# A change to a kernel

A Trainium2 kernel in Tile. Each change is traced through the code before it is run; then its result is given, and at the end why.

## The inputs

From the reference program:

~~~python
D_MODEL = 2048
BATCH = 1
SEQ = 256
DEPTH = 1
N_META = 16
POOL_WIDTH = D_MODEL // 2
POOL_WINDOWS = (2, 4, 8, 16)
N_POOL_GROUPS = len(POOL_WINDOWS)
POOL_GROUP_DIM = POOL_WIDTH // N_POOL_GROUPS
CONV_WIDTH = D_MODEL // 2
CONV_KERNEL = 31
D_FF = 4 * D_MODEL
IN_COLS = POOL_WIDTH + 2 * CONV_WIDTH + 2 * D_MODEL
RMS_EPS = 1e-6
LN_EPS = 1e-5
kernel_name = "hybrid_pool_conformer_gated_block"
_drawn_inputs = setup_inputs
def setup_inputs(seed: int = 0) -> dict:
    key = jax.random.key(seed)
    ks = jax.random.split(key, 24)
    f32 = jnp.float32
    n = lambda k, shape, s: jax.random.normal(k, shape, f32) * s
    gain = lambda k, shape: 1.0 + 0.05 * jax.random.normal(k, shape, f32)
    return {
        "x": jax.random.normal(ks[0], (BATCH, SEQ, D_MODEL), f32),
        "meta": n(ks[1], (N_META, D_MODEL), 1.0),
        "g_pre_mix": gain(ks[2], (DEPTH, D_MODEL)),
        "w_in": n(ks[3], (DEPTH, D_MODEL, IN_COLS), D_MODEL ** -0.5),
        "w_pool_grp": n(ks[4], (DEPTH, N_POOL_GROUPS, POOL_GROUP_DIM, POOL_GROUP_DIM), POOL_GROUP_DIM ** -0.5),
        "pool_scale": gain(ks[5], (DEPTH, POOL_WIDTH)),
        "w_pool_out": n(ks[6], (DEPTH, POOL_WIDTH, D_MODEL), POOL_WIDTH ** -0.5),
        "w_dw": n(ks[7], (DEPTH, CONV_KERNEL, CONV_WIDTH), CONV_KERNEL ** -0.5),
        "b_dw": n(ks[8], (DEPTH, CONV_WIDTH), 0.02),
        "conv_ln_g": gain(ks[9], (DEPTH, CONV_WIDTH)),
        "conv_ln_b": n(ks[10], (DEPTH, CONV_WIDTH), 0.02),
        "w_conv_out": n(ks[11], (DEPTH, CONV_WIDTH, D_MODEL), CONV_WIDTH ** -0.5),
        "w_o": n(ks[12], (DEPTH, D_MODEL, D_MODEL), D_MODEL ** -0.5),
        "g_post_mix": gain(ks[13], (DEPTH, D_MODEL)),
        "g_pre_mlp": gain(ks[14], (DEPTH, D_MODEL)),
        "w_up": n(ks[15], (DEPTH, D_MODEL, D_FF), D_MODEL ** -0.5),
        "w_down": n(ks[16], (DEPTH, D_FF, D_MODEL), D_FF ** -0.5),
        "g_post_mlp": gain(ks[17], (DEPTH, D_MODEL)),
    }
def setup_inputs(seed=0):
    import zlib
    import numpy as np
    out = dict(_drawn_inputs(seed))
    spreads = {}
    factors = {'b_dw': 3.682, 'conv_ln_b': 6.905}
    for name, (base, spread) in spreads.items():
        noise = np.random.default_rng([zlib.crc32(name.encode()), seed]).standard_normal(out[name].shape)
        drawn = base * np.exp(spread * noise) if base else spread * noise
        out[name] = __import__('jax').numpy.asarray(drawn.astype(out[name].dtype))
    for name, factor in factors.items():
        out[name] = (out[name] * factor).astype(out[name].dtype)
    return out
~~~

## The kernel

This version passes the check below. Parts that the changes do not touch are left out, as marked.

~~~python
from contextlib import ExitStack
import concourse.bass as bass
import concourse.tile as tile
from concourse import mybir
from concourse.masks import make_identity
from concourse._compat import with_exitstack
F32 = mybir.dt.float32
F32R = mybir.dt.float32r
AF = mybir.ActivationFunctionType
ALU = mybir.AluOpType
PSUM = bass.MemoryType.PSUM
P = 128
CK = 4
CW = 512
RMS_EPS = 1e-6
LN_EPS = 1e-5
@with_exitstack
def hybrid_block(ctx: ExitStack, tc: tile.TileContext, ins: dict, out: bass.AP):
    nc = tc.nc
    x = ins["x"][0]
    meta = ins["meta"]
    T, D = x.shape
    M = meta.shape[0]
    L = M + T
    NT = T // P
    KD = D // P
    w_in = ins["w_in"][0]
    w_grp = ins["w_pool_grp"][0]
    NG, GD, _ = w_grp.shape
    w_pool_out = ins["w_pool_out"][0]
    w_conv_out = ins["w_conv_out"][0]
    w_o = ins["w_o"][0]
    w_up = ins["w_up"][0]
    w_down = ins["w_down"][0]
    w_dw = ins["w_dw"][0]
    TAPS, CC = w_dw.shape
    PW = NG * GD
    KP = PW // P
    KC = CC // P
    FF = w_up.shape[1]
    PAD = TAPS - 1 - M
    assert PAD >= 0 and KP == KC == 8
    const = ctx.enter_context(tc.tile_pool(name="const", bufs=1))
    big = ctx.enter_context(tc.tile_pool(name="big", bufs=1))
    raws = ctx.enter_context(tc.tile_pool(name="raws", bufs=3))
    parts = ctx.enter_context(tc.tile_pool(name="parts", bufs=3))
    tmp = ctx.enter_context(tc.tile_pool(name="tmp", bufs=2))
    psA = ctx.enter_context(tc.tile_pool(name="psA", bufs=6, space=PSUM))
    psB = ctx.enter_context(tc.tile_pool(name="psB", bufs=2, space=PSUM))
    def f32(ap):
        return ap.bitcast(F32)
    def acc_tile(name):
        return psA.tile([P, CW], F32, tag="acc", name=name)
    def misc_tile(name):
# ... lines 55 to 70 stand in the diff
                 .rearrange("(k p) c -> p k c", p=P), shape) for kc in range(0, nk, ck)]
    NB = D // CW
    NP = FF // D
    G0 = PW + 2 * CC
    HALF = (2 * CK, CW // 2)
    HW_ = CW // 2
    stream = []
    for h in range(CC // HW_):
        for c0 in (PW, PW + CC):
            stream += columns(w_in, 0, KD, c0 + h * HW_, HALF)
    for h in range(PW // HW_):
        stream += columns(w_in, 0, KD, h * HW_, HALF)
    for h in range(2 * D // HW_):
        stream += columns(w_in, 0, KD, G0 + h * HW_, HALF)
    stream.append((w_grp.rearrange("g (k p) c -> p (g k) c", p=P), (NG * GD // P, GD)))
    for w, nk in ((w_pool_out, KP), (w_conv_out, KC)):
        for h in range(D // HW_):
# ... lines 88 to 93 stand in the diff
        for n in range(NB):
            stream += columns(w_down, i * KD, KD, n * CW)
    FIRST = KD // HALF[0]
    opened = []
    at = {"n": 0}
    def open_chunk():
# ... lines 100 to 109 stand in the diff
        for i in range(loads):
            sl = slice(i * rows // loads, (i + 1) * rows // loads)
            nc.sync.dma_start(raw[:, sl, :], src[:, sl, :])
        def piece(i):
            def f():
                sl = slice(i * k, (i + 1) * k)
                nc.scalar.copy(hi[:, sl, :], raw[:, sl, :])
                nc.vector.tensor_sub(lo[:, sl, :], raw[:, sl, :], f32(hi[:, sl, :]))
            return f
        opened.append((hi, lo, [piece(i) for i in range(pieces)]))
    def split_pieces(c):
        while opened[c][2]:
            opened[c][2].pop(0)()
    def fetch(ahead=2):
        for c in range(ahead + 1):
            if c == len(opened) and at["n"] < len(stream):
# ... lines 126 to 131 stand in the diff
    ones = const.tile([P, P], F32, name="ones")
    nc.gpsimd.memset(ones, 1.0)
    warm = const.tile([P, 1], F32, name="warm")
    def warm_up(func):
        nc.scalar.activation(warm, ones[:, 0:1], func)
    x_in = big.tile([P, NT, D], F32, tag="k8", bufs=2, name="x_in")
    m_in = big.tile([M, D], F32, tag="a", name="m_in")
    xv = x.rearrange("(t p) d -> p t d", p=P)
    XB = D // CW
    cols, n_cols = {}, 0
    for name in ("g_pre_mix", "pool_scale", "b_dw", "conv_ln_g", "conv_ln_b", "g_pre_mlp"):
        cols[name] = n_cols
        n_cols += ins[name].shape[1] // P
    vecs = const.tile([P, n_cols], F32, name="vecs")
    def load_rows(queue, *names):
        rows = const.tile([48, P], F32, name=f"rows_{names[0]}")
        n = 0
        for name in names:
            v = ins[name][0].rearrange("(k p) -> k p", p=P)
            queue.dma_start(rows[n:n + v.shape[0], :], v)
            n += v.shape[0]
        return rows, n, names[0]
    def rows_to_columns(rows, n, name):
        pv = misc_tile(f"pv_{name}")
        nc.tensor.transpose(pv[:, :n], rows[:n, :], ident[:n, :n])
        nc.vector.tensor_copy(vecs[:, cols[name]:cols[name] + n], pv[:, :n])
    def col(name, k):
        return vecs[:, cols[name] + k:cols[name] + k + 1]
    def load_x(b):
        sl = slice(b * CW, (b + 1) * CW)
        nc.sync.dma_start(x_in[:, :, sl], xv[:, :, sl])
    pre_rows = load_rows(nc.scalar, "g_pre_mix")
    nc.scalar.dma_start(m_in, meta)
    for b in range(XB):
        load_x(b)
        if b % 2 == 0:
            open_chunk()
    other_rows = load_rows(nc.gpsimd, "pool_scale", "b_dw", "conv_ln_g", "conv_ln_b", "g_pre_mlp")
    taps_in = big.tile([TAPS, CC], F32, tag="c", name="taps_in")
    nc.gpsimd.dma_start(taps_in, w_dw)
# ... lines 172 to 177 stand in the diff
        pt = acc_tile(f"xt_{k}")
        sl = slice(k * P, (k + 1) * P)
        nc.tensor.transpose(pt[:, 0:M], m_in[:, sl], ident[:M, :M])
        for t in range(NT):
            nc.tensor.transpose(pt[:, M + t * P:M + (t + 1) * P], x_in[:, t, sl], ident)
        nc.scalar.activation(u[:, k, 0, :], pt[:, :L], AF.Copy, scale=col("g_pre_mix", k))
        nc.vector.scalar_tensor_tensor(
            u[:, k, 1, :], pt[:, :L], col("g_pre_mix", k), f32(u[:, k, 0, :]),
            op0=ALU.mult, op1=ALU.subtract)
    def sq_tile(b, t):
        sl = slice(b * CW, (b + 1) * CW)
        junk = tmp.tile([P, CW], F32, tag="junk", bufs=1, name=f"sqx_{b}_{t}")
        src, n = (x_in[:, t, sl], P) if t < NT else (m_in[:, sl], M)
        nc.scalar.activation(junk[:n, :], src, AF.Square, accum_out=ssq[:n, t, b:b + 1])
    def newton(r, q, var):
        nc.vector.tensor_mul(q, r, r)
        nc.vector.tensor_mul(q, q, var)
        nc.vector.tensor_scalar(q, q, -0.5, 1.5, op0=ALU.mult, op1=ALU.add)
        nc.vector.tensor_mul(r, r, q)
    rb = const.tile([P, L], F32, name="rb")
    sc = {}
    def scale_roots():
        tot = tmp.tile([P, NT + 1], F32, tag="tot", name="tot0")
        nc.vector.reduce_sum(tot, ssq, axis=mybir.AxisListType.X)
# ... lines 202 to 207 stand in the diff
        for t in range(NT + 1):
            n = P if t < NT else M
            dg = tmp.tile([P, P], F32, tag="diag", bufs=3, name=f"diag_{t}")
            nc.vector.tensor_scalar_mul(dg[:n, :n], ident[:n, :n], r[:n, t:t + 1])
            sc["diag"].append(dg)
    def scale_rows():
        pb = misc_tile("pb")
        for t, lo_, n in [(NT, 0, M)] + [(t, M + t * P, P) for t in range(NT)]:
            nc.tensor.matmul(pb[:, lo_:lo_ + n], ones[:n, :], sc["diag"][t][:n, :n],
                             start=True, stop=True)
        nc.vector.tensor_copy(rb, pb[:, :L])
    def mm3(acc, hi, lo, act, k, cs, first, last):
        off = act.shape[3] - acc.shape[1]
        for n, (w, a) in enumerate(((hi, 0), (hi, 1), (lo, 0))):
            nc.tensor.matmul(acc, w[:, k[0], cs], act[:, k[1], a, off:],
                             start=first and n == 0, stop=last and n == 2)
    def mm2(acc, hi, lo, act, k, cs, first, last, ts=slice(0, T), begin=None):
        off = act.shape[3] - T
        ta = slice(off + ts.start, off + ts.stop)
        def high():
            nc.tensor.matmul(acc.rearrange("p (a t) -> p a t", a=2)[:, :, ts], hi[:, k[0], cs],
                             act[:, k[1], :, ta], start=first if begin is None else begin,
                             stop=last)
        def low():
            nc.tensor.matmul(acc[:, ts], lo[:, k[0], cs], act[:, k[1], 0, ta],
                             start=False, stop=False)
        for f in (low, high) if last else (high, low):
            f()
    def acc_tiles(name, n=CW // P):
        return [acc_tile(f"acc_{name}_{j}") for j in range(n)]
    def project(act, nk, evac, name, mm=mm2, width=CW, shape=HALF, fill=0.0):
        ck, cw = shape
        accs = [acc[:, :width] for acc in acc_tiles(name, cw // P)]
        for kc in range(nk // ck):
            hi, lo = fetch()
            for j, acc in enumerate(accs):
                for k in range(ck):
# ... lines 245 to 252 stand in the diff
        s = tmp.tile([P, T], F32, tag="sum", name=f"sum_{name}")
# ... lines 254 to 275 stand in the diff
        gv.append(v)
    def evac_g(j0):
        def f(j, acc):
# ... lines 279 to 287 stand in the diff
            c = first["split"] // HALF[0]
            if c == at["n"]:
                open_chunk()
            opened[c][2].pop(0)()
            first["split"] += 1
    first = {"split": 0}
    accs = [acc[:, :L] for acc in acc_tiles("v0", HW_ // P)]
    squares = [(b, t) for b in range(XB) for t in range(NT + 1)]
    LEAD = 3
    for k in range(-LEAD, KD):
        if k + LEAD < KD:
            x_tile(k + LEAD)
# ... lines 300 to 332 stand in the diff
        def f(j, acc):
# ... lines 334 to 340 stand in the diff
        return (sums[:, g * GK:KP, :], sums[:, KP + (g - 1) * GK:, :])[g % 2]
    def pool_items(g):
        w = 1 << g
        src = level(g - 1)[:, GK:, :] if g else z
        dst = level(g)
        lo_ = 2 * w - 1
        q0 = g * GK
        box = {}
        def add(q):
            def f():
                nc.vector.tensor_add(dst[:, q:q + GK, lo_:], src[:, q:q + GK, lo_:],
                                     src[:, q:q + GK, lo_ - w:L - w])
            return f
        def diff():
            box["dm"] = dm = tmp.tile([P, GK, T], F32, tag="junk", bufs=1, name=f"dm_{g}")
# ... lines 356 to 366 stand in the diff
    def sum_items(key, dst, src):
        def add4():
            nc.vector.tensor_add(dst()[:, 0:4, :], src()[:, 0:4, :], src()[:, 4:8, :])
        def add2():
            nc.vector.tensor_add(dst()[:, 0:2, :], dst()[:, 0:2, :], dst()[:, 2:4, :])
            nc.vector.tensor_add(dst()[:, 0, :], dst()[:, 0, :], dst()[:, 1, :])
        def across():
            ln[key] = ps = misc_tile(f"cs_{key}")
            nc.tensor.matmul(ps[:, :T], ones, dst()[:, 0, :], start=True, stop=True)
        return [(1.1, add4), (1.0, add2), LATER, (0, across)]
    def ln_start():
        ln["sq"] = big.tile([P, KC, T], F32, tag="a", name="sq")
    def ln_mean():
        ln["mean"] = mean = tmp.tile([P, T], F32, tag="v", bufs=5, name="mean")
        nc.vector.tensor_scalar_mul(mean, ln["m"][:, :T], 1.0 / CC)
    QW = 4
    def wide(ap):
        return ap[:, None, :].broadcast_to([P, QW, T])
    def ln_center(q):
# ... lines 386 to 418 stand in the diff
        for j in range(GK):
            q = g * GK + j
            acc = acc_tile(f"acc_grp_{q}")[:, :T]
# ... lines 422 to 430 stand in the diff
    def ln_items(q0):
        c = conv["c"][:, q0:q0 + QW, :]
# ... lines 433 to 459 stand in the diff
    def evac_conv(j0):
        def f(j, acc):
            s = tmp.tile([P, T], F32, tag="sum", name=f"conv_{j0 + j}")
            nc.vector.tensor_mul(s, acc, sg[1][:, j0 + j, :])
            nc.vector.tensor_add(s, s, sg[0][:, j0 + j, :])
            split(m, j0 + j, s)
# ... lines 466 to 474 stand in the diff
                                 start=kk == 0 and n == 0, stop=kk == nk - 1 and n == 2)
    def project_t(act, nk, evac, name):
        accs = acc_tiles(name, NT)
        for kc in range(nk // CK):
            hi, lo = fetch()
            for t, acc in enumerate(accs):
                block_t(acc, hi, lo, act, kc, nk, t)
                if kc == nk // CK - 1:
                    evac(t, acc)
    def project_t_but_two(act, nk, accs):
        n = nk // CK
        for kc in range(n - 2):
# ... lines 487 to 493 stand in the diff
    h1 = big.tile([P, NT, D], F32, tag="k8", bufs=2, name="h1")
    nc.gpsimd.dma_start(h1, xv)
    g_mix = big.tile([P, D], F32, tag="c", name="g_mix")
    nc.gpsimd.dma_start(g_mix, ins["g_post_mix"].broadcast_to([P, D]))
    g_mlp = big.tile([P, D], F32, tag="a", name="g_mlp")
    nc.gpsimd.dma_start(g_mlp, ins["g_post_mlp"].broadcast_to([P, D]))
    og = big.tile([P, NT, D], F32, tag="k8", bufs=2, name="og")
    class Norm:
        def __init__(self, name):
            self.ssq = const.tile([P, NT, NB], F32, name=f"ssq_{name}")
            self.v, self.q, self.r = (const.tile([P, NT, 1], F32, name=f"{n}_{name}")
                                      for n in "vqr")
        def start(self, t):
            nc.vector.reduce_sum(self.v[:, t], self.ssq[:, t, :NB - 1], axis=mybir.AxisListType.X)
            nc.vector.tensor_scalar(self.v[:, t], self.v[:, t], 1.0 / D, RMS_EPS,
                                    op0=ALU.mult, op1=ALU.add)
        def steps(self, t, times=None):
            v, q, r = self.v[:, t], self.q[:, t], self.r[:, t]
            def root():
                nc.vector.scalar_tensor_tensor(v, self.ssq[:, t, NB - 1:], 1.0 / D, v,
                                               op0=ALU.mult, op1=ALU.add)
                nc.scalar.activation(q, v, AF.Sqrt)
            def newton1():
                nc.vector.reciprocal(r, q)
                nc.vector.scalar_tensor_tensor(q, r, v, r, op0=ALU.mult, op1=ALU.mult)
            def newton2():
                nc.vector.tensor_scalar(q, q, -0.5, 1.5, op0=ALU.mult, op1=ALU.add)
            def newton3():
                if times is None:
                    nc.vector.tensor_mul(r, r, q)
                else:
                    nc.vector.scalar_tensor_tensor(r, r, times, q, op0=ALU.mult, op1=ALU.mult)
            return root, newton1, newton2, newton3
        def finish(self, t, times=None):
            for f in self.steps(t, times):
                f()
    norm1 = Norm("mix")
    norm3 = Norm("mlp")
    def square_of(src, norm, t, n, scale=1.0):
        junk = tmp.tile([P, CW], F32, tag="junk", bufs=1, name=f"sq_{norm}_{n}_{t}")
        nc.scalar.activation(junk, src, AF.Square, scale=scale, accum_out=norm[:, t, n:n + 1])
    def block(n):
        return slice(n * CW, (n + 1) * CW)
    def evac_o(n):
        def f(t, acc):
            square_of(acc, norm1.ssq, t, n)
            nc.vector.tensor_mul(og[:, t, block(n)], acc, g_mix[:, block(n)])
            if n == NB - 2:
                norm1.start(t)
        return f
    def residual(t, n):
        nc.vector.scalar_tensor_tensor(
            h1[:, t, block(n)], og[:, t, block(n)], norm1.r[:, t], h1[:, t, block(n)],
            op0=ALU.mult, op1=ALU.add)
    def m_of(k):
        return m[:, k, :, :]
# ... lines 550 to 574 stand in the diff
        def f(j, acc):
            s = halves(acc, f"up_{j0 + j}")
# ... lines 577 to 636 stand in the diff
            square_of(h1[:, t, block(n)], ssq2, t, n)
        return f
    def scale2():
# ... lines 640 to 646 stand in the diff
        sl = block(n)
        def f(t, acc):
            if i == 0:
                nc.vector.tensor_copy(F[:, t, sl], acc)
                return
            nc.vector.tensor_add(F[:, t, sl], F[:, t, sl], acc)
            if i < NP - 1:
                return
            square_of(F[:, t, sl], norm3.ssq, t, n, scale=r2[:, t:t + 1])
            nc.vector.tensor_mul(F[:, t, sl], F[:, t, sl], g_mlp[:, sl])
            if n == NB - 2:
                norm3.start(t)
            if n == NB - 1:
                norm3.finish(t, r2[:, t:t + 1])
                for q, (b0, b1) in enumerate(((0, 2), (2, 3), (3, 4))):
                    sl_ = slice(b0 * CW, b1 * CW)
                    nc.vector.scalar_tensor_tensor(
                        F[:, t, sl_], F[:, t, sl_], norm3.r[:, t], h1[:, t, sl_],
                        op0=ALU.mult, op1=ALU.add)
                    (nc.sync, nc.scalar)[q % 2].dma_start(ov[:, t, sl_], F[:, t, sl_])
        return f
    for i in range(NP):
        for h in range(1 if i == 0 else 0, NB):
            project(u2, KD, evac_up(h * CW // P), f"up{i}{h}", shape=(CK, CW), fill=1.0)
        for n in range(NB):
            evac = evac_down(i, n)
            if i < NP - 1 or n < NB - 1:
                project_t(f_of, KD, evac, f"dn{i}{n}")
                continue
            last_f = acc_tiles("f_last", NT)
            two = project_t_but_two(f_of, KD, last_f)
            for t in range(NT):
                project_t_two(f_of, KD, last_f, two, t)
                evac(t, last_f[t])
_INS = ["x", "meta", "g_pre_mix", "w_in", "w_pool_grp", "pool_scale", "w_pool_out", "w_dw",
        "b_dw", "conv_ln_g", "conv_ln_b", "w_conv_out", "w_o", "g_post_mix", "g_pre_mlp",
        "w_up", "w_down", "g_post_mlp"]
def kernel(**inputs):
    import numpy as _np
    import concourse.bacc as _bacc
# ... lines 687 to 699 left out
~~~

## The check

Each version is built for the chip and then run in the instruction-level simulator with its race detector on. The run must end, and the outputs must be finite and agree with the reference within bounds. A version can fail by a data race, a semaphore race, a deadlock, NaN or inf, wrong values, a read of memory that it has not written, or a refusal by the build. The simulator fills memory that was never written with NaN and refuses most reads of bytes that still belong to an earlier tile. Tile gives a tile its slot at its first write; tiles of one tag take their slots in the order in which the code first writes them, while other ready work may be reordered; a deadlock over slots is found when the kernel is built.

## Change 1, to the kernel above

~~~diff
--- before.py
+++ after.py
@@ -55,16 +55,29 @@
         return psB.tile([P, CW], F32, tag="misc", name=name)
     ctx.enter_context(tc.manual_schedule())
     pending = []
+    late = []
     LATER = (0, None)
+    FETCH = (0, late)
+    credit = {"us": 0.0}
+    def flush(n=0):
+        while len(late) > n:
+            late.pop(0)()
     def drain(us=None):
-        while pending and (us is None or us > pending[0][0] / 2):
-            cost, f = pending.pop(0)
-            if f is not None:
+        credit["us"] += us or 0.0
+        while pending and (us is None or credit["us"] >= pending[0][0]):
+            cost, f = pending[0]
+            if f is late and late:
+                if us is not None:
+                    break
+                flush()
+            pending.pop(0)
+            if callable(f):
                 f()
                 if us is not None:
-                    us -= cost
-            elif us is not None:
-                return
+                    credit["us"] -= cost
+            elif f is None and us is not None:
+                break
+        credit["us"] = min(credit["us"], pending[0][0]) if pending else 0.0
     def columns(w, k0, nk, c0, shape=(CK, CW)):
         ck, cw = shape
         return [(w[(k0 + kc) * P:(k0 + kc + ck) * P, c0:c0 + cw]
@@ -88,6 +101,7 @@
             stream += columns(w, 0, nk, h * HW_, HALF)
     for n in range(NB):
         stream += columns(w_o, 0, KD, n * CW)
+    spare = {len(stream) + 1: "s0", len(stream) + 2: "s1"}
     for i in range(NP):
         for h in range(NB):
             stream += columns(w_up, 0, KD, i * D + h * CW)
@@ -100,10 +114,14 @@
         n = at["n"]
         at["n"] += 1
         src, (rows, width) = stream[n]
-        raw, hi, lo = (
-            pool.tile([P, CK * CW], dt, tag=tag, name=f"{tag}_{n}")
-            .rearrange("p (k c) -> p k c", k=rows)
-            for pool, tag, dt in ((raws, "raw", F32), (parts, "hi", F32R), (parts, "lo", F32R)))
+        raw = raws.tile([P, CK * CW], F32, tag="raw", name=f"raw_{n}")
+        if n in spare:
+            both = big.tile([P, 2, CK * CW], F32R, tag=spare[n], name=f"parts_{n}")
+            hi, lo = both[:, 0, :], both[:, 1, :]
+        else:
+            hi, lo = (parts.tile([P, CK * CW], F32R, tag=tag, name=f"{tag}_{n}")
+                      for tag in ("hi", "lo"))
+        raw, hi, lo = (t.rearrange("p (k c) -> p k c", k=rows) for t in (raw, hi, lo))
         pieces = rows if n < FIRST + 1 else 1
         k = rows // pieces
         loads = 4 if n < FIRST else 1
@@ -126,6 +144,7 @@
                 open_chunk()
             if c < len(opened):
                 split_pieces(c)
+        flush()
         return opened.pop(0)[:2]
     ident = const.tile([P, P], F32, name="ident")
     make_identity(nc, ident)
@@ -172,6 +191,9 @@
     ssq = const.tile([P, NT + 1, XB], F32, name="ssq")
     nc.gpsimd.memset(ssq, 1.0)
     warm_up(AF.Sqrt)
+    idle = misc_tile("idle")
+    for _ in range(14):
+        nc.tensor.transpose(idle[:, :P], ident, ident)
     rows_to_columns(*pre_rows)
     u = big.tile([P, KD, 2, L], F32R, tag="um", name="u")
     def x_tile(k):
@@ -202,6 +224,7 @@
         nc.vector.tensor_scalar(tot, tot, 1.0 / D, RMS_EPS, op0=ALU.mult, op1=ALU.add)
         r, q = (tmp.tile([P, NT + 1], F32, tag="rs", bufs=5, name=f"rs_{n}_in") for n in "rq")
         nc.scalar.activation(q, tot, AF.Sqrt)
+        warm_up(AF.Sigmoid)
         nc.vector.reciprocal(r, q)
         newton(r, q, tot)
         sc["diag"] = []
@@ -245,8 +268,10 @@
                     kk = kc * ck + k
                     mm(acc, hi, lo, act, (k, kk), slice(j * P, (j + 1) * P), kk == 0, kk == nk - 1)
                 if kc == nk // ck - 1:
+                    flush(1)
                     evac(j, acc)
-            drain(fill)
+                if fill:
+                    drain(fill * P / cw)
     def halves(acc, name):
         t = tmp.tile([P, T], F32, tag="half", name=f"half_{name}")
         nc.scalar.copy(t, acc[:, :T])
@@ -254,22 +279,24 @@
         nc.vector.tensor_add(s, t, acc[:, T:])
         return s
     def split(dst, k, src):
-        nc.scalar.copy(dst[:, k, 0, :], src)
-        nc.vector.tensor_sub(dst[:, k, 1, :], src, f32(dst[:, k, 0, :]))
+        def f():
+            nc.scalar.copy(dst[:, k, 0, :], src)
+            nc.vector.tensor_sub(dst[:, k, 1, :], src, f32(dst[:, k, 0, :]))
+        late.append(f)
     taps = const.tile([P, KC, TAPS], F32, name="taps")
     conv = {}
     gv = []
     def conv_tile(q):
         def first():
-            nc.vector.tensor_scalar(conv["c"][:, q, :], conv["a"][:, q, 0:T], taps[:, q, 0:1],
-                                    col("b_dw", q), op0=ALU.mult, op1=ALU.add)
+            nc.scalar.activation(conv["c"][:, q, :], conv["a"][:, q, 0:T], AF.Identity,
+                                 scale=taps[:, q, 0:1], bias=col("b_dw", q))
         def tap(i):
             def f():
                 c = conv["c"][:, q, :]
                 nc.vector.scalar_tensor_tensor(c, conv["a"][:, q, i:i + T], taps[:, q, i:i + 1],
                                                c, op0=ALU.mult, op1=ALU.add)
             return f
-        return [(0.39, first)] + [(0.39, tap(i)) for i in range(1, TAPS)]
+        return [(0, first)] + [(0.39, tap(i)) for i in range(1, TAPS)]
     def evac_v(j, acc):
         v = tmp.tile([P, L], F32, tag="v", bufs=5, name=f"v_{j}")
         nc.vector.tensor_mul(v, acc[:, :L], rb)
@@ -279,9 +306,11 @@
             q = j0 + j
             g = tmp.tile([P, L], F32, tag="g", name=f"g_{q}")
             nc.vector.tensor_mul(g, acc[:, :L], rb)
-            nc.scalar.activation(g, g, AF.Sigmoid)
-            nc.vector.tensor_mul(conv["a"][:, q, PAD:], gv.pop(0), g)
-            pending.extend(conv_tile(q))
+            def gated():
+                nc.scalar.activation(g, g, AF.Sigmoid)
+                nc.vector.tensor_mul(conv["a"][:, q, PAD:], gv.pop(0), g)
+                pending.extend(conv_tile(q))
+            late.append(gated)
         return f
     def pieces_to(n):
         while first["split"] < min(n, (FIRST + 1) * HALF[0]):
@@ -300,33 +329,34 @@
         pieces_to(k + LEAD + 1 + max(k, 0) * 8 // KD)
         if k < 0:
             continue
-        for _ in range(1 if k >= 3 else 0):
-            if squares:
-                sq_tile(*squares.pop(0))
-        if k == KD - 1:
-            scale_roots()
+        if k >= HALF[0] and k % 2:
+            sq_tile(*squares.pop(0))
         for j, acc in enumerate(accs):
             mm3(acc, *opened[k // HALF[0]][:2], u, (k % HALF[0], k), slice(j * P, (j + 1) * P),
                 k == 0, k == KD - 1)
-    scale_rows()
     del opened[:FIRST]
-    for j, acc in enumerate(accs):
-        evac_v(j, acc)
-    rows_to_columns(*other_rows)
-    pt = misc_tile("taps_t")
-    for q in range(KC):
-        nc.tensor.transpose(pt[:, q * 32:q * 32 + TAPS], taps_in[:, q * P:(q + 1) * P],
-                            ident[:TAPS, :TAPS])
-    nc.vector.tensor_copy(
-        taps, pt[:, :KC * 32].rearrange("p (q t) -> p q t", t=32)[:, :, :TAPS])
-    warm_up(AF.Sigmoid)
-    conv["a"] = big.tile([P, KC, PAD + L], F32, tag="a", name="a")
-    nc.gpsimd.memset(conv["a"][:, :, :PAD], 0.0)
-    conv["c"] = big.tile([P, KC, T], F32, tag="c", name="c")
-    project(u, KD, evac_g(0), "g0", mm=mm3, width=L, fill=1.7)
+    for s_ in squares:
+        sq_tile(*s_)
+    def after_first():
+        scale_rows()
+        for j, acc in enumerate(accs):
+            evac_v(j, acc)
+    def tap_columns():
+        rows_to_columns(*other_rows)
+        pt = misc_tile("taps_t")
+        for q in range(KC):
+            nc.tensor.transpose(pt[:, q * 32:q * 32 + TAPS], taps_in[:, q * P:(q + 1) * P],
+                                ident[:TAPS, :TAPS])
+        nc.vector.tensor_copy(
+            taps, pt[:, :KC * 32].rearrange("p (q t) -> p q t", t=32)[:, :, :TAPS])
+        conv["a"] = big.tile([P, KC, PAD + L], F32, tag="a", name="a")
+        nc.gpsimd.memset(conv["a"][:, :, :PAD], 0.0)
+        conv["c"] = big.tile([P, KC, T], F32, tag="c", name="c")
+    pending += [(0, scale_roots), LATER, (0, after_first), LATER, (0, tap_columns)]
+    project(u, KD, evac_g(0), "g0", mm=mm3, width=L, fill=2.2)
     for h in range(1, CC // HW_):
-        project(u, KD, evac_v, f"v{h}", mm=mm3, width=L, fill=2.1)
-        project(u, KD, evac_g(h * HW_ // P), f"g{h}", mm=mm3, width=L, fill=1.7)
+        project(u, KD, evac_v, f"v{h}", mm=mm3, width=L, fill=2.5)
+        project(u, KD, evac_g(h * HW_ // P), f"g{h}", mm=mm3, width=L, fill=2.2)
     z = big.tile([P, KP, L], F32, tag="s1", name="z")
     GK = GD // P
     def evac_z(j0):
@@ -334,7 +364,7 @@
             nc.vector.tensor_mul(z[:, j0 + j, :], acc[:, :L], rb)
         return f
     for h in range(PW // HW_):
-        project(u, KD, evac_z(h * HW_ // P), f"z{h}", mm=mm3, width=L, fill=2.1)
+        project(u, KD, evac_z(h * HW_ // P), f"z{h}", mm=mm3, width=L, fill=2.5)
     d = big.tile([P, KP, 2, T], F32R, tag="k8", bufs=2, name="d")
     sums = big.tile([P, 2 * KP - GK, L], F32, tag="k8", bufs=2, name="sums")
     def level(g):
@@ -356,11 +386,11 @@
             nc.vector.scalar_tensor_tensor(
                 dm, dst[:, 0:GK, M:], 1.0 / (2 * w), z[:, q0:q0 + GK, M:],
                 op0=ALU.mult, op1=ALU.subtract)
-            nc.scalar.copy(d[:, q0:q0 + GK, 0, :], dm)
+            late.append(lambda: nc.scalar.copy(d[:, q0:q0 + GK, 0, :], dm))
         def low():
             nc.vector.tensor_sub(d[:, q0:q0 + GK, 1, :], box["dm"], f32(d[:, q0:q0 + GK, 0, :]))
         adds = [(0.65, add(q)) for q in range(0, KP - q0, GK)]
-        return adds[:1] + [(0.65, diff)] + (adds[1:] or [pending.pop(0)]) + [(0.65, low)]
+        return adds[:1] + [(0.65, diff)] + adds[1:] + [FETCH, (0.65, low)]
     pool = [item for g in range(NG) for item in pool_items(g)]
     pending[0:0] = pool
     ln = {}
@@ -386,33 +416,35 @@
         def f():
             c = conv["c"][:, q:q + QW, :]
             nc.vector.tensor_sub(c, c, wide(ln["mean"]))
-            nc.scalar.activation(ln["sq"][:, q:q + QW, :], c, AF.Square)
+            late.append(lambda: nc.scalar.activation(ln["sq"][:, q:q + QW, :], c, AF.Square))
         return f
     def ln_root():
         ln["var"], ln["r"], ln["q"] = (
             tmp.tile([P, T], F32, tag="v", bufs=5, name=f"ln_{n}") for n in ("var", "r", "q"))
         nc.vector.tensor_scalar(ln["var"], ln["v"][:, :T], 1.0 / CC, LN_EPS,
                                 op0=ALU.mult, op1=ALU.add)
-        nc.scalar.activation(ln["q"], ln["var"], AF.Sqrt)
-        warm_up(AF.Sigmoid)
+        def root():
+            nc.scalar.activation(ln["q"], ln["var"], AF.Sqrt)
+            warm_up(AF.Sigmoid)
+        late.append(root)
     def ln_newton():
         nc.vector.reciprocal(ln["r"], ln["q"])
         newton(ln["r"], ln["q"], ln["var"])
     pending += [(0, ln_start)] + sum_items("m", lambda: ln["sq"], lambda: conv["c"])
     pending += [(0.2, ln_mean)] + [(1.1, ln_center(q)) for q in range(0, KC, QW)]
-    pending += sum_items("v", lambda: ln["sq"], lambda: ln["sq"])
-    pending += [(0.2, ln_root), LATER, (1.8, ln_newton)]
+    pending += [FETCH] + sum_items("v", lambda: ln["sq"], lambda: ln["sq"])
+    pending += [(0.2, ln_root), FETCH, (1.8, ln_newton)]
     sg = [None, None]
     def evac_gate(b, j0):
         def f(j, acc):
             s = tmp.tile([P, T], F32, tag="sum", name=f"gate_{b}_{j0 + j}")
             nc.vector.tensor_mul(s, acc, rb[:, M:])
-            nc.scalar.activation(sg[b][:, j0 + j, :], s, AF.Sigmoid)
+            late.append(lambda: nc.scalar.activation(sg[b][:, j0 + j, :], s, AF.Sigmoid))
         return f
     for b in range(2):
         sg[b] = big.tile([P, KD, T], F32, tag=f"s{b}", name=f"sg{b}")
         for h in range(D // HW_):
-            project(u, KD, evac_gate(b, h * HW_ // P), f"gate{b}{h}", mm=mm3, width=T, fill=2.0)
+            project(u, KD, evac_gate(b, h * HW_ // P), f"gate{b}{h}", mm=mm3, width=T, fill=2.15)
     y = big.tile([P, KP, 2, T], F32R, tag="k8", bufs=2, name="y")
     hi, lo = fetch()
     for g in range(NG):
@@ -422,9 +454,9 @@
             for k in range(GK):
                 mm3(acc, hi, lo, d, (g * GK + k, g * GK + k), slice(j * P, (j + 1) * P),
                     k == 0, k == GK - 1)
-            s = tmp.tile([P, T], F32, tag="sum", name=f"grp_{q}")
-            nc.scalar.activation(s, acc, AF.Copy, scale=col("pool_scale", q))
-            split(y, q, s)
+            nc.scalar.activation(y[:, q, 0, :], acc, AF.Copy, scale=col("pool_scale", q))
+            nc.vector.scalar_tensor_tensor(y[:, q, 1, :], acc, col("pool_scale", q),
+                                           f32(y[:, q, 0, :]), op0=ALU.mult, op1=ALU.subtract)
     drain(2.0)
     def ln_out():
         ln["out"] = big.tile([P, KC, 2, T], F32R, tag="k8", bufs=2, name="s_act")
@@ -433,27 +465,30 @@
         sig = ln["sq"][:, q0:q0 + QW, :]
         def normed():
             nc.vector.tensor_mul(c, c, wide(ln["r"]))
-            for q in range(q0, q0 + QW):
-                g_b = dict(scale=col("conv_ln_g", q), bias=col("conv_ln_b", q))
-                nc.scalar.activation(ln["sq"][:, q, :], conv["c"][:, q, :], AF.Sigmoid, **g_b)
-                nc.scalar.activation(conv["c"][:, q, :], conv["c"][:, q, :], AF.Identity, **g_b)
+            def affine():
+                for q in range(q0, q0 + QW):
+                    g_b = dict(scale=col("conv_ln_g", q), bias=col("conv_ln_b", q))
+                    nc.scalar.activation(ln["sq"][:, q, :], conv["c"][:, q, :], AF.Sigmoid, **g_b)
+                    nc.scalar.activation(conv["c"][:, q, :], conv["c"][:, q, :], AF.Identity,
+                                         **g_b)
+            late.append(affine)
         def swish():
             nc.vector.tensor_mul(c, c, sig)
-            nc.scalar.copy(ln["out"][:, q0:q0 + QW, 0, :], c)
+            late.append(lambda: nc.scalar.copy(ln["out"][:, q0:q0 + QW, 0, :], c))
         def low():
             nc.vector.tensor_sub(ln["out"][:, q0:q0 + QW, 1, :], c,
                                  f32(ln["out"][:, q0:q0 + QW, 0, :]))
         return [(1.1, f) for f in (normed, swish, low)]
     def ln_act():
         a_, b_ = ln_items(0), ln_items(QW)
-        pending[0:0] = [a_[0], b_[0], a_[1], b_[1], a_[2], b_[2]]
+        pending[0:0] = [a_[0], b_[0], FETCH, a_[1], b_[1], FETCH, a_[2], b_[2]]
     pending += [(0, ln_out), (0, ln_act)]
     def evac_pool(j0):
         def f(j, acc):
             nc.vector.tensor_mul(sg[0][:, j0 + j, :], acc, sg[0][:, j0 + j, :])
         return f
     for h in range(D // HW_):
-        project(y, KP, evac_pool(h * HW_ // P), f"po{h}", mm=mm3, width=T, fill=2.0)
+        project(y, KP, evac_pool(h * HW_ // P), f"po{h}", mm=mm3, width=T, fill=2.4)
     drain()
     warm_up(AF.Sqrt)
     m = big.tile([P, KD, 2, T], F32R, tag="um", name="m")
@@ -466,9 +501,9 @@
         return f
     for h in range(D // HW_):
         project(ln["out"], KC, evac_conv(h * HW_ // P), f"co{h}", mm=mm3, width=T)
-    def block_t(acc, hi, lo, act, kc, nk, t):
+    def block_t(acc, hi, lo, act, kc, nk, t, ks=range(CK)):
         ts_ = slice(t * P, (t + 1) * P)
-        for k in range(CK):
+        for k in ks:
             kk = kc * CK + k
             for n, (a_, w_) in enumerate(((0, hi), (0, lo), (1, hi))):
                 nc.tensor.matmul(acc, act(kk)[:, a_, ts_], w_[:, k, :],
@@ -487,7 +522,7 @@
             hi, lo = fetch()
             for t, acc in enumerate(accs):
                 block_t(acc, hi, lo, act, kc, nk, t)
-        return [fetch(), fetch(0)]
+        return [fetch(), fetch(3)]
     def project_t_two(act, nk, accs, two, t):
         for i, (hi, lo) in enumerate(two):
             block_t(accs[t], hi, lo, act, nk // CK - 2 + i, nk, t)
@@ -550,25 +585,23 @@
     for n in range(NB - 1):
         project_t(m_of, KD, evac_o(n), f"o{n}")
     u2 = big.tile([P, KD, 2, T], F32R, tag="um", name="u2")
-    def transposes(t, b):
-        pt = misc_tile(f"ht_{t}_{b}")
-        for i in range(CK):
-            k = b * CK + i
-            nc.tensor.transpose(pt[:, i * P:(i + 1) * P], h1[:, t, k * P:(k + 1) * P], ident)
-        return pt
-    def u2_tile(t, b, pt, i):
-        k = b * CK + i
-        sl = slice(t * P, (t + 1) * P)
-        src = pt[:, i * P:(i + 1) * P]
-        nc.scalar.activation(u2[:, k, 0, sl], src, AF.Copy, scale=col("g_pre_mlp", k))
-        nc.vector.scalar_tensor_tensor(
-            u2[:, k, 1, sl], src, col("g_pre_mlp", k), f32(u2[:, k, 0, sl]),
-            op0=ALU.mult, op1=ALU.subtract)
-    def u2_block(t, b):
-        pt = transposes(t, b)
-        for i in range(CK):
-            u2_tile(t, b, pt, i)
-    f_act = [big.tile([P, KD // 2, 2, T], F32R, tag=f"s{b}", name=f"f_act{b}") for b in range(2)]
+    def u2_tiles(t0, n, k0, nk):
+        pt = misc_tile(f"ht_{t0}_{k0}").rearrange("p (k c) -> p k c", k=nk)
+        for i in range(nk):
+            for t in range(n):
+                nc.tensor.transpose(pt[:, i, t * P:(t + 1) * P],
+                                    h1[:, t0 + t, (k0 + i) * P:(k0 + i + 1) * P], ident)
+        sl = slice(t0 * P, (t0 + n) * P)
+        def high():
+            for i in range(nk):
+                nc.scalar.activation(u2[:, k0 + i, 0, sl], pt[:, i, :], AF.Copy,
+                                     scale=col("g_pre_mlp", k0 + i))
+        def low(i):
+            nc.vector.scalar_tensor_tensor(
+                u2[:, k0 + i, 1, sl], pt[:, i, :], col("g_pre_mlp", k0 + i),
+                f32(u2[:, k0 + i, 0, sl]), op0=ALU.mult, op1=ALU.subtract)
+        return high, low
+    f_act = []
     def f_of(k):
         return f_act[k // (KD // 2)][:, k % (KD // 2), :, :]
     def evac_up(j0):
@@ -577,60 +610,82 @@
             nc.vector.scalar_tensor_tensor(s, s, 0.0, s, op0=ALU.max, op1=ALU.mult)
             split(f_act[(j0 + j) // (KD // 2)], (j0 + j) % (KD // 2), s)
         return f
-    assert NT == 2 and NB == 4
+    assert NT == 2 and NB == 4 and CK == 4
     last_o = acc_tiles("o_last", NT)
     two = project_t_but_two(m_of, KD, last_o)
     project_t_two(m_of, KD, last_o, two, 0)
     evac_o(NB - 1)(0, last_o[0])
     norm1.finish(0)
-    for b in range(NB):
-        residual(0, b)
-    project_t_two(m_of, KD, last_o, two, 1)
-    pts = [transposes(0, b) for b in range(2)]
+    for n in range(NB):
+        residual(0, n)
+    block_t(last_o[1], *two[0], m_of, NB - 2, KD, 1)
+    block_t(last_o[1], *two[1], m_of, NB - 1, KD, 1, (0, 1))
+    high, low = u2_tiles(0, 1, 0, CK)
+    high()
+    for i in range(CK):
+        low(i)
+    block_t(last_o[1], *two[1], m_of, NB - 1, KD, 1, (2, 3))
     square_of(last_o[1], norm1.ssq, 1, NB - 1)
+    high, low = u2_tiles(0, 1, CK, CK)
+    nc.vector.tensor_mul(og[:, 1, block(NB - 1)], last_o[1], g_mix[:, block(NB - 1)])
     chain = norm1.steps(1)
     chain[0]()
-    nc.vector.tensor_mul(og[:, 1, block(NB - 1)], last_o[1], g_mix[:, block(NB - 1)])
-    u2_tile(0, 0, pts[0], 0)
-    chain[1]()
-    u2_tile(0, 0, pts[0], 1)
-    chain[2]()
-    u2_tile(0, 0, pts[0], 2)
-    chain[3]()
-    u2_tile(0, 0, pts[0], 3)
+    high()
+    for i, f in enumerate(chain[1:]):
+        f()
+        low(i)
     residual(1, 0)
+    low(CK - 1)
     residual(1, 1)
+    accs = acc_tiles("up00")
+    ups = [fetch(0) for _ in range(3)]
+    def up_first(kc, t, ks=range(CK)):
+        for k in ks:
+            for j, acc in enumerate(accs):
+                kk = kc * CK + k
+                mm2(acc, *ups[kc], u2, (k, kk), slice(j * P, (j + 1) * P), False, False,
+                    slice(t * P, (t + 1) * P), begin=t == 0 and kk == 0)
+    up_first(0, 0)
+    up_first(1, 0, (0, 1))
+    high, low = u2_tiles(1, 1, 0, CK)
+    high()
     for i in range(CK):
-        u2_tile(0, 1, pts[1], i)
-    accs = acc_tiles("up00")
-    hi, lo = fetch(0)
-    def up_first(t):
-        for k in range(CK):
-            for j, acc in enumerate(accs):
-                mm2(acc, hi, lo, u2, (k, k), slice(j * P, (j + 1) * P), False, False,
-                    slice(t * P, (t + 1) * P), begin=t == 0 and k == 0)
-    up_first(0)
-    u2_block(1, 0)
-    if True:
-        open_chunk()
-        split_pieces(0)
-    u2_block(1, 1)
+        low(i)
+    up_first(1, 0, (2, 3))
+    high, low = u2_tiles(1, 1, CK, CK)
+    high()
+    for i in range(CK):
+        low(i)
     residual(1, 2)
-    u2_block(0, 2)
     residual(1, 3)
-    u2_block(0, 3)
-    up_first(1)
-    u2_block(1, 2)
-    u2_block(1, 3)
-    ssq2 = const.tile([P, NT, NB], F32, name="ssq2")
-    for kc in range(1, NB):
-        hi, lo = fetch()
+    up_first(0, 1)
+    for k0 in (8, 10):
+        high, low = u2_tiles(0, NT, k0, 2)
+        high()
+        low(0)
+        low(1)
+    up_first(1, 1)
+    for k0 in (12, 14):
+        high, low = u2_tiles(0, NT, k0, 2)
+        high()
+        low(0)
+        low(1)
+    for kc in (2, 3):
+        hi, lo = ups[2] if kc == 2 else fetch()
+        if kc == 2:
+            open_chunk()
+            split_pieces(0)
         for j, acc in enumerate(accs):
             for k in range(CK):
                 kk = kc * CK + k
                 mm2(acc, hi, lo, u2, (k, kk), slice(j * P, (j + 1) * P), False, kk == KD - 1)
             if kc == NB - 1:
+                if not f_act:
+                    f_act += [big.tile([P, KD // 2, 2, T], F32R, tag=f"s{b}", name=f"f_act{b}")
+                              for b in range(2)]
+                flush(1)
                 evac_up(0)(j, acc)
+    ssq2 = const.tile([P, NT, NB], F32, name="ssq2")
     r2 = const.tile([P, NT], F32, name="r2")
     def square_h1(t, n):
         def f():
@@ -640,7 +695,7 @@
         nc.vector.reduce_sum(r2, ssq2, axis=mybir.AxisListType.X)
         nc.vector.tensor_scalar(r2, r2, 1.0 / D, RMS_EPS, op0=ALU.mult, op1=ALU.add)
         nc.vector.reciprocal(r2, r2)
-    pending += [(1, square_h1(t, n)) for t in range(NT) for n in range(NB)] + [LATER, (1, scale2)]
+    pending += [(1, square_h1(t, n)) for t in range(NT) for n in range(NB)] + [LATER, LATER, (1, scale2)]
     F = big.tile([P, NT, D], F32, tag="k8", bufs=2, name="F")
     ov = out[0].rearrange("(t p) d -> p t d", p=P)
     def evac_down(i, n):
~~~

### Trace

1. The hunks, in the diff's order.
- `late`, `FETCH`, `credit`, `flush` and a new `drain`: Python-side emission order only.
- `spare`: two chunk indices mapped to `big` tags `s0` and `s1`; `open_chunk` puts hi/lo of those chunks into one `[P, 2, 2048]` F32R tile.
- `fetch` flushes `late`; 14 `idle` transposes go into a `misc` bank; `warm_up(AF.Sigmoid)` moves.
- `project` drains per `j`; `split`, `evac_g`, `evac_gate` and the pool/LN scalar parts become late; the first conv tap moves to ScalarE.
- The start phase becomes `pending` items; fills change; group evacuation writes `y` directly.
- `block_t` gets `ks`; the last fetch is `fetch(3)`.
- `u2_tiles` replaces the old blocks; the o/up seam is interleaved; `f_act` and `ssq2` are created later.

2. Start phase. Does anything read `rb`, `taps` or `conv["a"]` too early? For g0, cw=256 gives two `j` and two `kc`, each drain adding 2.2*128/256=1.1.
- kc0 j0 runs `scale_roots`, and `LATER` breaks.
- kc0 j1 runs `after_first` (writes `rb`, evacuates v0).
- kc1 j0 runs `evac_g`, which reads `rb`, then `tap_columns`.
- kc1 j1 evacuates the second tile; two `gated` stay late.
- The next `fetch` flushes them, and `conv["a"]`, `taps` and `vecs` exist by then.

`after_first` reads the outer `accs`, which is rebound only at up00. psA holds v0's two and g0's two, under six. Closed.

3. Squares: 4*3=12; k=9, 11, 13, 15 pop four, and `for s_ in squares` emits eight, all before `scale_roots` is run. `m_in` (tag `a`) and `x_in` have no later reader. `taps_in` (tag `c`) is read by the transposes before `conv["c"]` is first written. Closed. `idle` writes a misc bank that nobody reads; `ident` is already made, and the psB slot is free once the transposes end.

4. Late work against tags with two buffers. Can a `sum` or `g` tile be written while two older ones still have unemitted reads? `flush(1)` leaves at most one late item, then `evac` writes a new tile and appends one. With j=0, 1, 2: s2 takes s0's slot after s0's `split` was emitted. If a drain appended X between, `flush(1)` pops s0 as well. Two slots suffice. `halves` uses its `half` tile at once.

5. Closures: `evac_gate` binds `b` as a parameter, `ln_center` binds `q` and `c`, and `diff` binds `dm` and `q0`. The last `gated` of g3 is flushed by the first z `fetch`, so all conv taps enter `pending` before the LN items. `gv.pop(0)` follows v order. `v` has five slots; a pair of v tiles, later mean/var/r/q, fits.

6. `z` and `sg[1]` share tag `s1`, so the pool items that read `z` should be emitted before gate b=1 writes. Drains are 2.15*128/256=1.075, four per project.
- Project 0: add and diff; add; add and add, then `FETCH` blocks because the gate left late work, and credit becomes 0.
- Project 1, kc0: `FETCH` and low; add and diff; kc1: add; add; blocked.
- Project 2: low; add and diff; add; blocked.
- Project 3: low; add and diff; blocked through kc1.
- Project 4: last `FETCH` and low.

The eight projects of b=0 cover it. Each `dm` (tag `junk`, one buffer) has its late copy and `low` emitted before the next `diff`. `sums` is then free for `y`, and `d` is complete before the group matmuls.

7. LN: two centres append Squares, `FETCH` waits for them, then the sums read `sq`. `root` is late and `FETCH` precedes `ln_newton`. `ln_act` inserts after its own pop. The final `drain()` flushes at each `FETCH`, and the last items are `low`, so `ln["out"]` is whole. Its first write comes after the group loop's last read of `d`, which frees the `k8` slot.

8. Operands. The first tap is `out = func(scale * in + bias)` with two `[P,1]` pointers, which the Trainium skill's page on ScalarE activation LUTs allows. For `y`, the VectorE op has one PSUM tensor (`acc`) plus SBUF, within the one-PSUM-input rule of the skill's PSUM page. Both write SBUF.

9. Spare chunks. Let S be the first w_up chunk. `fetch()` for S-2 leaves `[S-1, S]` open; `fetch(3)` opens S+1 and S+2, which `spare` maps to `s0` and `s1`. `parts` holds S-2, S-1, S: three slots. Bytes: 2*2048*4=16384, equal to `sg` at 16*256*4. `sg` was last read in `evac_conv`. Raw slots are reused only after `split_pieces` of their older chunks. `ups` pops S, S+1, S+2. S+3 reuses S-2's parts, and kc=3 opens S+4 and S+5 into those of S-1 and S, whose reads are emitted. `f_act` is first written after `ups[1]` and `ups[2]` are read. Closed.

10. The seam: `m` and `u2` both have tag `um` in `big` with bufs=1. The first `high()` writes `u2`, yet `block_t(last_o[1], *two[1], m_of, NB - 1, KD, 1, (2, 3))` reads `m` later in the text. Is this a cycle? ScalarE's `u2` write waits for `m`'s release, which waits for those matmuls. Just ahead of them TensorE has the `ht_0_0` transposes, needing `h1[:,0]` (residuals emitted earlier) and a free misc bank. The matmuls need `two[1]`, already split, and `m`, already flushed. None needs `high` or `low`. The work is ready and may pass the blocked write, so the stall resolves. Only a strict global order inside `manual_schedule` would turn it into a slot deadlock; that body is not printed.

11. `u2` coverage. t=0, k0-3 precede `up_first(0,0)`. For k4-7, `chain[1:]` gives low 0, 1, 2, then `low(CK - 1)`, before `up_first(1,0,(0,1))`. t=1, k0-7 come before `up_first(0,1)`; k8-15 for both t are written before kc=2. Residual (1,2) and (1,3) precede the k>=8 transposes. `pt` is 4*128 or 2*256 columns, one bank. Two misc buffers suffice.

12. Accumulation: `begin` is true only at t=0, kk=0, once per accumulator bank. It clears the whole bank's bits, so t=1's first high matmul overwrites its columns and the low one adds. kk covers 0-15 for both halves; `stop` falls at kk=15. psA: two `last_o` plus four up00, exactly six.

13. `ssq2`: eight squares cost 1 each, with 0.25 per `j` making 1 per kc; the twelve kc of up h=1..3 finish them and `scale2` long before `r2` is read at i=NP-1. The late `split` into `f_act` is flushed by the down projection's first `fetch`.

14. Weighing: no read without a prior write, no bank or buffer overrun and no altered arithmetic was found. The riskiest access is the first `u2` write before the last `m` read; it closes because the `(2, 3)` matmuls depend on nothing behind that write. A build deadlock there is the remaining possibility. The forecast is a pass.

Verdict before the run: it passes the check (chance of passing: 80 in 100).

### Result

The version passed the check.

## Why change 1 passed

A near version read memory that it had not written, or went out of bounds:

~~~text
RuntimeError: Attempt to read data for sbuf tensor rb_140 (id: 23) accessed memory that's uninitialized
~~~

From that version to this one:

~~~diff
--- before.py
+++ after.py
@@ -353,5 +353,5 @@
         nc.gpsimd.memset(conv["a"][:, :, :PAD], 0.0)
         conv["c"] = big.tile([P, KC, T], F32, tag="c", name="c")
-    pending += [(0, scale_roots), LATER, LATER, (0, after_first), LATER, (0, tap_columns)]
+    pending += [(0, scale_roots), LATER, (0, after_first), LATER, (0, tap_columns)]
     project(u, KD, evac_g(0), "g0", mm=mm3, width=L, fill=2.2)
     for h in range(1, CC // HW_):
~~~

The narrowest point is the first use of `rb` by `evac_g`. The change moves its write into the queue: `pending += [(0, scale_roots), LATER, (0, after_first), LATER, (0, tap_columns)]`.

For g0, `project` has 16/8 = 2 values of `kc` and 256/128 = 2 of `j`. That makes four drains of 1.1 each, and each `LATER` ends one drain.
- kc0 j0 runs `scale_roots`.
- kc0 j1 runs `after_first`, whose `scale_rows` writes `rb`.
- kc1 j0 first calls `evac_g`'s `nc.vector.tensor_mul(g, acc[:, :L], rb)`, then drains `tap_columns`.

`rb` is therefore written one drain before `evac_g` first reads it. The late `gated` items run at the next `fetch`, after `conv["a"]` and `taps` exist.

The near version has one more `LATER`. It uses up kc0 j1, and `after_first` is left for the drain of kc1 j0. `project` calls `evac(j, acc)` before that drain, so `evac_g` reads `rb` unwritten. The message names exactly that tensor: "sbuf tensor rb_140 ... accessed memory that's uninitialized".

The deciding rule comes from the code and the message: the read is emitted before the write, so the read does not wait for the write.

On a chip. No chip run of this version is shown, and a pass in the simulator leaves that open.

The trace in hindsight. The forecast was right. Step 2 decided it: its four drains, with `after_first` at kc0 j1 and `evac_g` at kc1 j0, are the order that the near version breaks by one drain. The recounts agree: 12 squares as four plus eight, 1.1 and 1.075 per drain, 16384 bytes for the spare chunks, six `acc` banks at the seam. Step 10 rested on the unprinted body of `manual_schedule` and left a slot deadlock open over tag `um`; the pass settles that this version builds and ends, though not why the builder allows it. Step 2 did not note that the `rb` margin is a single drain.

To carry over. When straight-line setup becomes items of a queue emptied between evacuations, count the drains up to the first evacuation that reads each produced buffer, taking every break marker as one whole drain and checking whether evacuation or drain comes first in the loop body.
